# A change to a kernel

A Trainium2 kernel in raw Bass. Each change is traced through the code before it is run; then its result is given, and at the end why.

## The inputs

From the reference program:

~~~python
D_MODEL = 1024
BATCH = 1
SEQ = 2048
DEPTH = 1
DEC_BATCH = 8
DEC_SEQ = 16
PAST_LEN = 1024
CHUNK = 64
N_META = 16
Q_BLOCK = 128
H_A = 8
DH_A = 64
H_I = 4
D_IDX = 64
TOPK_MAX = 256
H_B = 4
DH_B = 64
DV_B = 2 * DH_B
D_MIX = H_A * DH_A + H_B * DV_B
D_FF = 4 * D_MODEL
SPLITS = (H_A * DH_A, DH_A, DH_A, H_I * D_IDX, D_IDX, H_I, H_B * 2 * DH_B, H_B * 2 * DH_B, H_B * DV_B)
D_IN = H_A * DH_A + 2 * DH_A + H_I * D_IDX + D_IDX + H_I + 2 * H_B * 2 * DH_B + H_B * DV_B
EPS = 1e-6
kernel_name = "hybrid_dsa_diffattn_streaming_step"
_drawn_inputs = setup_inputs
def setup_inputs(seed: int = 0) -> dict:
    key = jax.random.key(seed)
    ks = jax.random.split(key, 24)
    f32 = jnp.float32
    nrm = lambda k, s, sc: jax.random.normal(k, s, f32) * sc
    return {
        'x_prompt': nrm(ks[0], (BATCH, SEQ, D_MODEL), 1.0),
        'x_sample': nrm(ks[1], (DEC_BATCH, DEC_SEQ, D_MODEL), 1.0),
        'cache_a_k': nrm(ks[2], (DEPTH, DEC_BATCH, PAST_LEN, DH_A), 1.0),
        'cache_a_v': nrm(ks[3], (DEPTH, DEC_BATCH, PAST_LEN, DH_A), 1.0),
        'cache_a_idx_k': nrm(ks[4], (DEPTH, DEC_BATCH, PAST_LEN, D_IDX), 1.0),
        'cache_b_k': nrm(ks[5], (DEPTH, DEC_BATCH, PAST_LEN, H_B, 2, DH_B), 1.0),
        'cache_b_v': nrm(ks[6], (DEPTH, DEC_BATCH, PAST_LEN, H_B, DV_B), 1.0),
        'meta_tokens': nrm(ks[7], (N_META, D_MODEL), 1.0),
        'attn_norm_g': 1.0 + nrm(ks[8], (DEPTH, D_MODEL), 0.02),
        'w_in': nrm(ks[9], (DEPTH, D_MODEL, D_IN), D_MODEL ** -0.5),
        'idx_k_norm_g': 1.0 + nrm(ks[10], (DEPTH, D_IDX), 0.02),
        'idx_k_norm_b': nrm(ks[11], (DEPTH, D_IDX), 0.02),
        'lambda_q1': nrm(ks[12], (DEPTH, DH_B), 0.1),
        'lambda_k1': nrm(ks[13], (DEPTH, DH_B), 0.1),
        'lambda_q2': nrm(ks[14], (DEPTH, DH_B), 0.1),
        'lambda_k2': nrm(ks[15], (DEPTH, DH_B), 0.1),
        'subln_g': 1.0 + nrm(ks[16], (DEPTH, DV_B), 0.02),
        'w_o': nrm(ks[17], (DEPTH, D_MIX, D_MODEL), D_MIX ** -0.5),
        'mlp_norm_g': 1.0 + nrm(ks[18], (DEPTH, D_MODEL), 0.02),
        'w_up': nrm(ks[19], (DEPTH, D_MODEL, D_FF), D_MODEL ** -0.5),
        'w_down': nrm(ks[20], (DEPTH, D_FF, D_MODEL), D_FF ** -0.5),
        'final_norm_g': 1.0 + nrm(ks[21], (D_MODEL,), 0.02),
    }
def setup_inputs(seed=0):
    import zlib
    import numpy as np
    out = dict(_drawn_inputs(seed))
    spreads = {}
    factors = {'lambda_q2': 8.0,
     'subln_g': 5.308,
     'mlp_norm_g': 3.489,
     'final_norm_g': 7.623,
     'idx_k_norm_b': 2.766}
    for name, (base, spread) in spreads.items():
        noise = np.random.default_rng([zlib.crc32(name.encode()), seed]).standard_normal(out[name].shape)
        drawn = base * np.exp(spread * noise) if base else spread * noise
        out[name] = __import__('jax').numpy.asarray(drawn.astype(out[name].dtype))
    for name, factor in factors.items():
        out[name] = (out[name] * factor).astype(out[name].dtype)
    return out
~~~

## The kernel

This version passes the check below. Parts that the changes do not touch are left out, as marked.

~~~python
from contextlib import ExitStack
from dataclasses import dataclass
import numpy as np
import concourse.bass as bass
from concourse import mybir
F32 = mybir.dt.float32
F32R = mybir.dt.float32r
ALU = mybir.AluOpType
ACT = mybir.ActivationFunctionType
AX = mybir.AxisListType
ds = bass.ds
P = 128
# ... lines 13 to 16 left out
H_A, H_I, H_B, DH, DV_B = 8, 4, 4, 64, 128
# ... lines 18 to 35 left out
HALF = PT // 2
# ... lines 37 to 45 left out
    banks = banks_of(cols)
# ... lines 47 to 49 left out
    NG = len(tgroups)
# ... lines 51 to 55 left out
        def sb(name, shape, dt=F32):
            return ctx.enter_context(nc.sbuf_tensor(tag + name, shape, dt))
        def sem(name):
            sems.append(nc.alloc_semaphore(tag + name))
            return sems[-1]
# ... lines 61 to 79 left out
        idn = sb("idn", [P, P])
# ... lines 81 to 103 left out
        s_tr = sem("s_tr")
# ... lines 105 to 107 left out
        last = NT
# ... lines 109 to 188 left out
            def products(n, par, b):
                a, size = banks[b]
                rows = rows_of(n)
                if after(n, 1):
                    pe.wait_ge(s_z, n * NB + (b + 1 - NB))
                for c in range(DC):
                    mm = chunk(n, par, b, c)
                mm.then_inc(s_acc, 1)
# ... lines 197 to 210 left out
            def transposes(n, part):
                rows = rows_of(n)
                if part == 0:
                    pe.wait_ge(s_slo, n + 1)
                for k, (g, size) in list(enumerate(tgroups))[slice(0, TB) if part == 0 else slice(TB, NG)]:
                    if k >= TB or after(n, 1):
                        pe.wait_ge(s_tz, n * NG + (k + 1 - TB))
                    for q in range(size):
                        tr = pe.transpose(tps[k % TB][:, q, 0:rows],
                                          flat[0:rows, (g + q) * P:(g + q + 1) * P].bitcast(F32),
                                          idn[0:rows, 0:rows])
                    tr.then_inc(s_tr, 1)
# ... lines 223 to 253 left out
            def take(n, tile):
                rows = rows_of(n)
                if after(n, 1):
                    act.wait_ge(s_tst, n * 16)
                for k, (g, size) in enumerate(tgroups):
                    act.wait_ge(s_tr, n * NG + (k + 1))
                    act.activation(tz[:, g:g + size, 0:rows], tps[k % TB][:, 0:size, 0:rows],
                                   ACT.Copy).then_inc(s_tz, 1)
                act.wait_ge(s_tz, n * NG + NG)
                act.dma_start(t_out[:, :, ds(row_of(n), rows)], tz[:, :, 0:rows]).then_inc(s_tst, 16)
# ... lines 264 to 297 left out
            def take(n, par, b):
                rows = rows_of(n)
                a, size = banks[b]
                if b == 0:
                    dve.wait_ge(s_rms, n + 1)
                    if after(n, 1):
                        dve.wait_ge(s_zst, n * 16)
                        dve.wait_ge(s_slo, n)
                dve.wait_ge(s_acc, n * NB + (b + 1))
                dve.tensor_scalar(z[0:rows, a:a + size], acc[b][0:rows, 0:size],
                                  rms[0:rows, par:par + 1], None, ALU.mult).then_inc(s_z, 1)
# ... lines 309 to 348 left out
    for copy in range(2):
# ... lines 350 to 362 left out
    halves = [-(-n // L) for n in n_of]
# ... lines 364 to 375 left out
        def sb(name, shape, dt=F32):
            return ctx.enter_context(nc.sbuf_tensor("q" + name, shape, dt))
        def sem(name):
            sems.append(nc.alloc_semaphore("q" + name))
            return sems[-1]
# ... lines 381 to 390 left out
        S = [sb(f"S{i}", [P, PKEYS]) for i in range(2)]
# ... lines 392 to 428 left out
        early = Relay(rows.tiles, rows.S, rows.v, rows.widths,
                      sb("junk", [P, max(n_of[t] for t in rows.tiles)], mybir.dt.int8),
                      *([sem(f"s_{name}{i}") for i in range(len(rows.tiles))]
                        for name in ("row", "width", "count", "step", "mid")))
# ... lines 433 to 730 left out
def select_step(dve, s_sel, base, k, S, D, table, junk, v, powers, widths, n, given=None, by_sign=lambda h: False,
                at=None):
# ... lines 733 to 810 left out
def picking_plan(sections, act_tiles, act_rows, dve_tiles, dve_rows, lag, early=0):
# ... lines 812 to 898 left out
    for s, (count, slots) in enumerate(sections):
# ... lines 900 to 921 left out
def act_bisect(act, chain, i, h, powers, bounds):
# ... lines 923 to 926 left out
    if h == 0:
        act.wait_ge(chain.s_load[r], 16 * (i // len(chain.S) + 1))
        act.activation(widths[:, :], powers[:, :], ACT.Copy, scale=bounds[:, t:t + 1]).then_inc(chain.s_pick, 1)
# ... lines 930 to 935 left out
    act.activation(step, cnt, ACT.Sign, bias=chain.limits[:, t:t + 1], scale=-1.0).then_inc(chain.s_pick, 1)
    act.wait_ge(chain.s_pick, base + count_step(h, 1) + 2)
    if h == 0:
        act.activation(mid, step, ACT.Copy, scale=widths[:, 1:2]).then_inc(chain.s_pick, 1)
# ... lines 940 to 997 left out
def bytes_of(shape, dt):
    count = 1
    for n in shape[1:]:
        count *= n
    return -(-count * (1 if dt == mybir.dt.int8 else 4) // 32) * 32
class Floor:
    def __init__(self, nc, base):
        self.nc, self.base, self.next, self.top, self.at = nc, base, 0, 0, {}
    def place(self, name, shape, dt=F32):
        size = bytes_of(shape, dt)
        self.at[name] = self.next, size
        tensor = self.nc.alloc_sbuf_tensor_at(name, shape, dt, offset=self.base + self.next)
        self.next += size
        self.top = max(self.top, self.next)
        return tensor
    def start_of(self, name):
        return self.at[name][0]
# ... lines 1015 to 1021 stand in the diff
    blk = [t + 2 for t in tiles]
    nearest = [P * (PT - 1 - t) for t in tiles]
    masked = [t > 0 for t in tiles]
    first_masked = 0 if masked[0] else 1
    halves = [-(-n // L) for n in n_of]
    groups = [-(-b // 4) for b in blk]
    KEYS = n_of[-1]
    XW = blk[-1] * P
    VG = groups[-1]
    NG = TN * JOBS
    SLOPE = SLOPE_A + [s for s in SLOPE_B for _ in range(2)]
    def applied(g):
        return g % JOBS < H_A or g % 2 == 1
    if True:
        def sb(name, shape, dt=F32):
            return floor.place(tag + name, shape, dt)
        def sem(name):
            return new_sem(tag + name)
        FAR = nearest[-1]
        K = sb("K", [P, KM - 1, KEYS], F32R)
        QA = [sb(f"QA{i}", [P, H_A, 2, P], F32R) for i in range(QR)]
        DA = [sb(f"DA{i}", [P, KEYS]) for i in range(2)]
        V = sb("V", [P, blk[-1], VCOLS])
# ... lines 1045 to 1053 stand in the diff
        lv = sb("lv", [P, 8])
        half = sb("half", [P, 4])
        mx = sb("mx", [P, 4, 4])
        sm = sb("sm", [P, 4])
        ri = sb("ri", [P, 4])
        cf = sb("cf", [P, 2])
        fs = sb("fs", [P, 8])
        idn = sb("idn", [P, P])
        LG = psum("LG", [P, 2, L])
        TP = [psum(f"TP{i}", [P, 4, P]) for i in range(2)]
        PV = [psum(f"PV{i}", [P, 512]) for i in range(2)]
# ... lines 1065 to 1067 left out
        s_v = [sem(f"s_v{c}") for c in range(VG)]
# ... lines 1069 to 1081 left out
        s_ex = sem("s_ex")
        s_ri = sem("s_ri")
        s_cf = sem("s_cf")
        s_cb = sem("s_cb")
        s_tr = sem("s_tr")
# ... lines 1087 to 1092 stand in the diff
        s_fo = sem("s_fo")
        s_ft = sem("s_ft")
        s_fc = sem("s_fc")
        s_fs = sem("s_fs")
        def halves_before(g):
            return sum(halves[i // JOBS] for i in range(g))
        def groups_before(g):
# ... lines 1100 to 1105 stand in the diff
            banks, bank_use = [], {}
            def bank(kind, n, free):
                bank_use[kind, n] = len(banks)
                banks.append(free)
            for g in range(NG):
                t, m = divmod(g, JOBS)
# ... lines 1112 to 1120 stand in the diff
        bank_of, bank_use = bank_users()
        def run_sync(sp):
            def keys(t):
# ... lines 1124 to 1128 left out
            def queries(dst, t, first, maps, done):
                load_queries(sp, dst[t % QR][:, :, :, :].bitcast(F32), qT, first, maps // 2, T0 + t, done[t % QR])
            def values(c):
                a, b = 4 * c, min(4 * c + 4, blk[-1])
                sp.dma_start(V[:, a:b, :], kv[a * P:b * P, KCOLS:KV].rearrange("(b p) v -> p b v", p=P))\
                    .then_inc(s_v[c], 16)
# ... lines 1135 to 1137 left out
            first, rest = (slice(0, 1), slice(1, ABLK))
            for part, done in ((first, s_q0), (rest, s_qa[0])):
                for copy in range(2):
                    sp.dma_start(QA[0][copy * DH:(copy + 1) * DH, :, :, :].bitcast(F32)
                                 .rearrange("d (h b) u q -> d h b (u q)", h=2)[:, :, part, :],
                                 qT[T0, :, part, :, :].rearrange("(h d) b u q -> d h b (u q)", h=2)).then_inc(done, 16)
# ... lines 1144 to 1161 left out
            for t in range(TN):
                if t > 0:
                    store(t - 1)
                if t + QR < TN:
                    sp.wait_ge(s_qk, halves_before(t * JOBS + H_A))
                    queries(QA, t + QR, 0, H_A, s_qa)
                    sp.wait_ge(s_qk, halves_before((t + 1) * JOBS))
# ... lines 1169 to 1172 left out
        def run_gpsimd(pool):
            pool.memset(half[:, :], -0.5).then_inc(s_half, 1)
            def load_mask(t):
                if t >= first_masked + 2:
                    pool.wait_ge(s_lx, halves_before((t - 2) * JOBS + H_A))
# ... lines 1178 to 1187 left out
            def inverse_rms(t):
                pool.wait_ge(s_fq, 4 * (t + 1))
# ... lines 1190 to 1201 left out
            for t in range(TN):
                if t == TN - 1:
                    then().prepare(pool)
                inverse_rms(t)
                if first_masked + 2 <= t + 2 < TN:
# ... lines 1207 to 1220 stand in the diff
                if m == 0:
                    pe.wait_ge(s_ka[t], 16)
                if m == (1 if t == 0 else 0):
                    pe.wait_ge(s_qa[t % QR], QDMA * (t // QR + 1))
                if m == H_A:
# ... lines 1226 to 1232 stand in the diff
                    for b in range(k * L, min(k * L + L, n_of[t]), 512):
                        size = min(512, n_of[t] - b)
                        for u in range(2):
# ... lines 1236 to 1276 stand in the diff
                for k in range(2):
                    bank = free_bank()
                    for j in range(4):
                        c = 4 * k + j
                        tr = pe.transpose(bank[:, j, :], O[t % 2][:, c * P:(c + 1) * P], idn[:, :])
                    tr.then_inc(s_ft, 1)
# ... lines 1283 to 1299 stand in the diff
            def softmax(g):
                t = g // JOBS
                act.wait_ge(s_lx, halves_before(g + 1))
                if g >= 4:
                    act.wait_ge(s_ri, (g - 4) // 2 + 1)
                    if (g - 4) % JOBS >= H_A:
                        act.wait_ge(s_cf, combined_before(g - 3 + g % 2))
                k = halves[t] - 1
# ... lines 1308 to 1325 stand in the diff
                if t > 0:
                    act.wait_ge(s_fs, 16 * t)
                for k in range(2):
                    act.wait_ge(s_ft, 2 * t + k + 1)
                    act.activation(OT[:, 4 * k:4 * k + 4, :], TP[bank_use[("f", 2 * t + k)] % 2][:, :, :],
                                   ACT.Copy).then_inc(s_fc, 1)
            softmax(0)
            softmax(1)
            act.wait_ge(s_lam, 2)
            act.activation(lv[:, 2:4], lv[:, 0:2], ACT.Exp).then_inc(s_lam, 1)
            for g in range(NG):
# ... lines 1337 to 1343 stand in the diff
        def run_vector(dve):
            for i in range(XB):
                dve.memset(X[i][:, :], 0.0).then_inc(s_x0, 1)
            dve.wait_ge(s_x0, XB)
            def take(g):
                t, m = divmod(g, JOBS)
                n = n_of[t]
# ... lines 1351 to 1357 stand in the diff
                if m == 0 and picked and t > 0:
                    dve.wait_ge(s_da, t)
                for k in range(halves[t]):
# ... lines 1361 to 1366 left out
                    dve.tensor_tensor_reduce(out=X[g % XB][:, a:b], in0=LG[:, h % 2, 0:b - a], in1=D,
# ... lines 1368 to 1370 left out
            def invert_sums(g):
                i = g % 4
                dve.wait_ge(s_ex, g + 2)
                if g >= 4:
                    dve.wait_ge(s_out, outputs_before(g - 2))
                dve.reciprocal(ri[:, i:i + 2], sm[:, i:i + 2]).then_inc(s_ri, 1)
            def combine(g):
                n = n_of[g // JOBS]
                i, j = g % 4, combined_before(g)
                c = cf[:, j % 2:j % 2 + 1]
                dve.wait_ge(s_ri, g // 2 + 1)
                dve.tensor_scalar(c, sm[:, i:i + 1], lv[:, 5:6], ri[:, i + 1:i + 2], ALU.mult, ALU.mult)\
                    .then_inc(s_cf, 1)
# ... lines 1384 to 1404 stand in the diff
                        dve.wait_ge(s_fq, 4 * t + h)
                    dve.tensor_tensor_reduce(out=OM[:, :], in0=o, in1=o, scale=1.0, scalar=0.0, op0=ALU.mult,
                                             op1=ALU.add, accum_out=fs[:, h:h + 1]).then_inc(s_fq, 1)
            def finish_scale(t):
                dve.wait_ge(s_fr, t + 1)
                for h in range(H_B):
                    o = O[t % 2][:, H_A * DH + h * DV_B:H_A * DH + (h + 1) * DV_B]
# ... lines 1412 to 1419 left out
            take(0)
            take(1)
            take(2)
            dve.wait_ge(s_c, 64)
            for i in range(2):
                dve.tensor_tensor_reduce(out=OM[:, i * DH:(i + 1) * DH], in0=lam4[:, 2 * i, :],
# ... lines 1426 to 1431 left out
            dve.tensor_scalar(gB[:, :], gB[:, :], 1.0 - LAM_INIT, None, ALU.mult).then_inc(s_lam, 1)
            dve.wait_ge(s_lam, 6)
# ... lines 1434 to 1449 stand in the diff
                if m == 0 and t > 0:
                    finish_scale(t - 1)
                if g - NG in (-6, -4, -2, -1):
                    then().low_part(dve, (-6, -4, -2, -1).index(g - NG))
            output(NG - 1)
            finish(TN - 1)
            finish_scale(TN - 1)
        last = (TN - 1) * JOBS
        return Attention(Programs(run_sync, run_gpsimd, run_tensor, run_scalar, run_vector),
                         [LG[:, i, :].rearrange("p (a b) -> p a b", a=2) for i in range(2)]
                         + [TP[i][:, :, :].rearrange("p a b -> p (a b)") for i in range(2)]
                         + [PV[i][:, :] for i in range(2)],
                         idn,
                         (s_lx, halves_before(last + H_A)), (s_qk, halves_before(last + H_A)),
                         (s_qk, halves_before(last + H_A + 3)), (s_qk, halves_before(NG)),
                         (s_lx, halves_before(NG)), (s_out, outputs_before(NG)), (s_fc, 2 * TN), s_fs)
def attend_sample(nc, cache_ka, cache_kb, cache_va, cache_vb, kv, qS, dist, slopes, pick, spread, ident, lambdas,
                  sub_g, oA, oB, oT, hosted, scores, masks, bounds, rows):
    Q = DEC_SEQ
    B = DEC_BATCH
    NB = -(-SKEYS // P)
    XW = NB * P
    GROUPS = -(-NB // 4)
    JOBS = 2 * B
    banks = banks_of(SKEYS)
# ... lines 1475 to 1479 left out
    with ExitStack() as ctx:
        def sb(name, shape, dt=F32):
            return ctx.enter_context(nc.sbuf_tensor("s" + name, shape, dt))
        def sem(name):
            sems.append(nc.alloc_semaphore("s" + name))
            return sems[-1]
        KA = sb("KA", [P, B, SKEYS])
        KB = [sb(f"KB{i}", [P, H_B, SKEYS]) for i in range(2)]
        VA = sb("VA", [P, B, NB, DH])
# ... lines 1489 to 1491 left out
        QB = sb("QB", [P, B, H_B, 2, Q])
        WI = sb("WI", [P, B])
        WS = sb("WS", [P, B // 2, P])
        PK = sb("PK", [P, Q])
        SPr = sb("SPr", [P, B, P], F32R)
        S = sb("S", [P, SKEYS])
# ... lines 1498 to 1500 left out
        X = [sb(f"X{i}", [P, XW]) for i in range(2)]
        PTr = [sb(f"PTr{i}", [P, 4, P]) for i in range(3)]
        OAs = sb("OAs", [P, B, DH])
        OBs = sb("OBs", [P, B, DV_B])
        ZK = X[0][:, 0:KCOLS]
        QI = OBs[:, :, :].rearrange("p b (h i) -> p b h i", i=Q)
        HD = [sb(f"HD{i}", [P, N_META + P * HALF]) for i in range(2)]
        O = KB[1][:, 0, 0:D_MODEL]
        SP = [PTr[i][:, :, :] for i in range(2)]
        R = [X[i][:, 0:SKEYS] for i in range(2)]
# ... lines 1511 to 1513 left out
        OM = KB[0][:, 0, 0:2 * H_B * DV_B].rearrange("p (m e) -> p m e", m=2 * H_B)
# ... lines 1515 to 1526 left out
        ri = sb("ri", [P, 2])
        fs = sb("fs", [P, 8])
        idn = sb("idn", [P, P])
        LG = ctx.enter_context(nc.psum_tensor("sLG", [P, 3 * 512], F32))
        SC = ctx.enter_context(nc.psum_tensor("sSC", [P, 3, 512], F32))
        PV = [ctx.enter_context(nc.psum_tensor(f"sPV{i}", [P, 512], F32)) for i in range(2)]
# ... lines 1533 to 1560 left out
        s_ex = sem("s_ex")
        s_tr = sem("s_tr")
        s_pt = sem("s_pt")
        s_pvg = sem("s_pvg")
        s_ri = sem("s_ri")
        s_out = sem("s_out")
# ... lines 1567 to 1570 left out
        s_fq = sem("s_fq")
# ... lines 1572 to 1581 left out
        on = {"act": Relay(hosted, [sb(f"actS{t}", [P, N_META + P * (t + 1)]) for t in hosted],
                           [sb(f"actv{t}", [P, 8]) for t in hosted], [sb(f"actw{t}", [P, HALVINGS]) for t in hosted],
                           sb("actjunk", [P, N_META + P * (max(hosted) + 1)], mybir.dt.int8),
                           *([sem(f"s_act{name}{t}") for t in hosted]
                             for name in ("load", "width", "count", "step", "mid"))),
              "early": rows}
# ... lines 1588 to 1709 left out
        def _(pe):
            pe.wait_ge(s_id, 32)
            for j in range(5):
                tr = pe.transpose(PV[j // 4][:, (j % 4) * P:(j % 4 + 1) * P], ZK[:, j * P:(j + 1) * P], idn[:, :])
# ... lines 1714 to 1767 left out
                def transposes(k):
                    n = g * GROUPS + k
                    if n >= 3:
                        pe.wait_ge(s_pt, n - 2)
                    else:
                        pe.wait_ge(s_sb, 1)
                    for j in range(4 * k, min(4 * k + 4, NB)):
                        tr = pe.transpose(SC[:, n % 3, (j % 4) * P:(j % 4 + 1) * P],
                                          X[g % 2][:, j * P:(j + 1) * P], idn[:, :])
                    tr.then_inc(s_tr, 1)
                def products(k):
                    n = g * GROUPS + k
                    if k == 0 and g >= 2:
                        pe.wait_ge(s_out, g - 1)
                    pe.wait_ge(s_pt, n + 1)
                    for j in range(4 * k, min(4 * k + 4, NB)):
                        if kind == 0:
                            for h in range(H_B):
                                r = slice(h * 2 * Q, (h + 1) * 2 * Q)
                                mm = pe.matmul(PV[g % 2][r, 0:DV_B], PTr[n % 3][:, j % 4, r],
                                               VB[b % 2][:, j, h * DV_B:(h + 1) * DV_B],
                                               start=(j == 0), stop=(j == NB - 1), tile_position=(0, h * 2 * Q))
                        else:
                            mm = pe.matmul(PV[g % 2][:, 0:DH], PTr[n % 3][:, j % 4, :], VA[:, b, j, :],
                                           start=(j == 0), stop=(j == NB - 1))
                    mm.then_inc(s_pvg, 1)
# ... lines 1794 to 1817 left out
            def softmax(g):
                act.wait_ge(s_nm, g + 1)
                kind = g // B
                act.activation(X[g % 2][:, 0:SKEYS], X[g % 2][:, 0:SKEYS], ACT.Exp,
                               bias=nm[:, g % 2:g % 2 + 1], scale=sl[:, 1 - kind:2 - kind],
                               accum_out=sm[:, g % 2:g % 2 + 1]).then_inc(s_ex, 1)
            def take(g):
                for k in range(GROUPS):
                    if k == 2 and g < B:
                        act_section(act, B + 2 * g)
                    n = g * GROUPS + k
                    size = min(4, NB - 4 * k) * P
                    act.wait_ge(s_tr, n + 1)
                    if n == 0:
                        act.wait_ge(s_dr, 1)
                    if n >= 3:
                        act.wait_ge(s_pvg, n - 2)
                    act.activation(PTr[n % 3][:, :, :].rearrange("p j q -> p (j q)")[:, 0:size],
                                   SC[:, n % 3, 0:size], ACT.Copy).then_inc(s_pt, 1)
# ... lines 1837 to 1872 left out
        def _(dve):
# ... lines 1874 to 1911 left out
            def take(g):
                kind = g // B
                i = g % 2
                dve.wait_ge(s_qk, g + 1)
                if g >= 2:
                    dve.wait_ge(s_tr, GROUPS * (g - 1))
                if kind == 0:
                    dve.tensor_tensor_reduce(out=X[i][:, 0:SKEYS], in0=LG[:, 0:SKEYS], in1=DT[:, :], scale=1.0,
                                             scalar=-3.0e38, op0=ALU.add, op1=ALU.max,
                                             accum_out=mx[:, i:i + 1]).then_inc(s_lx, 1)
                else:
                    dve.tensor_scalar(X[i][:, 0:SKEYS], LG[:, 0:SKEYS], 1.0, -3.0e38, ALU.mult, ALU.max,
                                      accum_out=mx[:, i:i + 1]).then_inc(s_lx, 1)
                dve.wait_ge(s_lx, g + 1)
                dve.tensor_scalar(nm[:, i:i + 1], mx[:, i:i + 1], sl[:, 3 - kind:4 - kind], None, ALU.mult)\
                    .then_inc(s_nm, 1)
            def output(g):
                kind, b = divmod(g, B)
                i = g % 2
                dve.wait_ge(s_ex, g + 1)
                dve.reciprocal(ri[:, i:i + 1], sm[:, i:i + 1]).then_inc(s_ri, 1)
                dve.wait_ge(s_ri, g + 1)
                dve.wait_ge(s_pvg, GROUPS * (g + 1))
                if kind == 0:
                    ins = dve.tensor_scalar(OBs[:, b, :], PV[i][:, 0:DV_B], ri[:, i:i + 1], None, ALU.mult)
                else:
                    ins = dve.tensor_scalar(OAs[:, b, :], PV[i][:, 0:DH], ri[:, i:i + 1], None, ALU.mult)
                ins.then_inc(s_out, 1)
# ... lines 1940 to 2003 left out
def feed_forward(nc, floor, regions, att, new_sem, tag, first, sizes, x, oT, w_o, w_up, w_down, gain, final_g, y,
# ... lines 2005 to 2015 left out
    if True:
        room = {name: [a, b] for name, a, b, names in regions}
        home = {tensor: name for name, a, b, names in regions for tensor in names}
        def sb(name, shape, dt=F32):
            region = room[home.get(name, "spare")]
            floor.next = region[0]
            tensor = floor.place(tag + name, shape, dt)
            region[0] = floor.next
            assert region[0] <= region[1], (name, home.get(name), region)
            return tensor
        def sem(name):
            return new_sem(tag + name)
# ... lines 2028 to 2032 left out
        U_hi = sb("U_hi", [P, FC, MT], F32R)
        U_lo = sb("U_lo", [P, FC, MT], F32R)
        RU = sb("RU", [P, MT])
        H = sb("H", [P, NT2, D_MODEL])
        Y = sb("Y", [P, NT2, D_MODEL])
# ... lines 2038 to 2040 left out
        idn = att.idn
# ... lines 2042 to 2082 left out
        def chain(name, tiles, rows):
            last = [max(tiles[i::rows]) for i in range(rows)]
# ... lines 2085 to 2089 left out
        if hosted:
# ... lines 2091 to 2098 left out
            on = {"act": chain("a", hosted[0], 2), "dve": chain("d", hosted[1], 1)}
            act_plan, dve_plan, closing, closed_in = picking_plan(
                ([(1, 1)] * OW + ([(0, 0), (0, 1), (1, 1), (1, 1)] + [(1, 1), (2, 1)] * 2) * UPS) * len(sizes),
# ... lines 2102 to 2107 stand in the diff
                if what == "bisect":
                    dve_bisect(dve, on[kind], i, h, powers, bd)
                else:
# ... lines 2111 to 2115 left out
        def groups(engine, group):
# ... lines 2117 to 2152 left out
        def load_first(sp):
            sp.wait_ge(*att.heads_taken)
            w_o_pieces(sp, 0)
        def run_sync(sp):
            def group(g, nt, final):
# ... lines 2158 to 2167 left out
                else:
                    for t in range(nt):
                        sp.wait_ge(s_t5, g * NT1 + t + 1)
                        sp.dma_start(y[token(g, t):token(g, t) + P, :], Y[:, t, :]).then_inc(s_ye, 16)
                    sp.wait_ge(s_ye, 16 * nt)
            groups(sp, group)
        def load_o(pool, g, t):
# ... lines 2175 to 2177 left out
            pool.wait_ge(att.stored, 16 * min(g * NT1 + t + 1, HALF))
            pool.dma_start(TR[t % 2][:, :, :], oT[:, :, token(g, t):token(g, t) + P]).then_inc(s_o[t % 2], 16)
        def prepare(pool):
# ... lines 2181 to 2188 left out
            pool.wait_ge(*att.heads_queried)
            load_o(pool, 0, 0)
            load_o(pool, 0, 1)
        def run_gpsimd(pool):
# ... lines 2193 to 2202 left out
            pool.wait_ge(att.stored, 16 * HALF)
# ... lines 2204 to 2206 left out
            def group(g, nt, final):
# ... lines 2208 to 2210 left out
                for t in range(nt):
                    pool.wait_ge(s_sq, g * NT1 + t + 1)
                    pool.tensor_tensor(Y[:, t, :], zero, zero, ALU.add).then_inc(s_y0, 1)
# ... lines 2214 to 2235 left out
        def three(pe, out, stationary, moving, first, last):
            for i, (a, b) in enumerate(((0, 0), (0, 1), (1, 0))):
                for o, m in zip(out, moving):
                    mm = pe.matmul(o, stationary[a], m[b], start=first and i == 0, stop=last and i == 2)
            return mm
        def out_product(pe, g, nt, t, h):
# ... lines 2242 to 2255 left out
            for c in range(DC):
# ... lines 2257 to 2259 left out
                mm = three(pe, [out_bank(g, u)], (A_hi[:, c, tok], A_lo[:, c, tok]),
# ... lines 2261 to 2265 left out
        def run_tensor(pe):
            def group(g, nt, final):
# ... lines 2268 to 2270 left out
                def transposes(t):
                    pe.wait_ge(s_dv, base + h_whole(t, nt))
                    for i in range(2):
                        u = t_at(t, nt) + i
                        if u - 3 > h_whole(t, nt):
                            pe.wait_ge(s_dv, base + (u - 3))
                        for q in range(4):
                            c = 4 * i + q
                            tr = pe.transpose(out_bank(g, u)[:, q * P:q * P + P], H[:, t, c * P:c * P + P], idn[:, :])
                        tr.then_inc(s_dn, 1)
# ... lines 2281 to 2286 left out
                def up_product(k, f, tok, out, whole):
                    for c in range(DC):
                        col = slice(c * F + f * P, c * F + f * P + P)
                        mm = three(pe, out, (W_hi[0][:, col], W_lo[0][:, col]),
# ... lines 2291 to 2305 left out
                def pair(k):
# ... lines 2307 to 2314 left out
                    for quad in quads(nt):
                        for f in range(FC):
                            if quad[0] == 0:
                                pe.wait_ge(s_ul, g * FCS + k * FC + (f + 1 + ONE))
                            for o in quad:
# ... lines 2320 to 2324 left out
                                mm = three(pe, [down_bank(nt, o)], (U_hi[:, f, tok], U_lo[:, f, tok]),
# ... lines 2326 to 2448 left out
        def run_vector(dve):
# ... lines 2450 to 2472 left out
            def group(g, nt, final):
# ... lines 2474 to 2511 left out
                def pair(k):
                    for f in range(FC):
                        c = g * FCS + k * FC + f
                        dve.wait_ge(s_u2, c + 1)
                        dve.tensor_tensor(U_lo[:, f, 0:nt * P], RU[:, 0:nt * P],
                                          U_hi[:, f, 0:nt * P].bitcast(F32), ALU.subtract).then_inc(s_ul, 1)
# ... lines 2518 to 2548 left out
                def output(t):
                    if g == 0 and t == 0:
                        dve.wait_ge(s_gF, 16)
                    dve.wait_ge(s_t4, g * NT1 + t + 1)
                    dve.scalar_tensor_tensor(Y[:, t, :], H[:, t, :], ss[:, 3, t:t + 1], gF[:, :],
                                             ALU.mult, ALU.mult).then_inc(s_t5, 1)
# ... lines 2555 to 2563 left out
def prompt_part(nc, tags, tiles, sizes, kT, kv, qT, masks, dist, ident, lambdas, sub_g, oT, x, w_o, w_up, w_down,
                gain, final_g, y, hosted=(), scores=None, bounds=None):
    sems = []
    with ExitStack() as ctx:
# ... lines 2568 to 2570 left out
        def psum(name, shape):
            return ctx.enter_context(nc.psum_tensor(tags[0] + name, shape, F32))
# ... lines 2573 to 2575 left out
        att = attend_prompt(nc, floor, psum, new_sem, tags[0], tiles, kT, kv, qT, masks, dist, ident, lambdas, sub_g,
                            oT, lambda: entry[0])
        a = tags[0]
        keys, spare = floor.start_of(a + "K"), floor.top
        first_queries, distances = floor.start_of(a + "QA0"), floor.start_of(a + "DA0")
        values = floor.start_of(a + "V")
        early = ["W_raw0", "W_raw1"], ["W_hi0", "W_lo0"], ["A_hi", "A_lo"]
        if hosted:
# ... lines 2584 to 2590 stand in the diff
                       ("queries", first_queries, distances, ["TR0", "TR1"]),
                       ("distances", distances, values, early[0]),
                       ("rows", values, values + 20480, ["H"]),
                       ("rest", values + 20480, spare - 512, ["U_hi", "U_lo", "W_hi1", "W_lo1", "Y", "RU", "gF"]),
                       ("spare", spare, limit, [])]
        mlp, made = feed_forward(nc, floor, regions, att, new_sem, tags[1], tiles[0], sizes, x, oT, w_o, w_up, w_down,
# ... lines 2597 to 2600 left out
        def _(sp):
            att.programs.sync(sp)
# ... lines 2603 to 2620 left out
FIRST = [4, 5, 6]
EARLY = [1, 7, 2, 3]
LATE = [15, 9, 14, 10, 13], [12, 11, 8]
def streaming_step(nc, xT, x, w_keys, w_queries, attn_gain, q_scale, idx_norm, ident, p_dist, s_dist, slopes, pick,
# ... lines 2625 to 2627 left out
    kT = nc.dram_tensor("kT", (P, KM, ROWS), F32).ap()
    qT = nc.dram_tensor("qT", (PT, P, QBLK, 2, P), F32).ap()
# ... lines 2630 to 2632 left out
    masks = nc.dram_tensor("masks", (SEQ, PKEYS), F32).ap()
# ... lines 2634 to 2638 left out
    with ExitStack() as ctx:
        def sb(name, shape):
            return ctx.enter_context(nc.sbuf_tensor("e" + name, shape, F32))
# ... lines 2642 to 2650 left out
def kernel(**inputs):
# ... lines 2652 to 2672 left out
    last = SEQ - P + N_META
# ... lines 2674 to 2719 left out
~~~

## The check

Each version is built for the chip and then run in the instruction-level simulator with its race detector on. The run must end, and the outputs must be finite and agree with the reference within bounds. A version can fail by a data race, a semaphore race, a deadlock, NaN or inf, wrong values, a read of memory that it has not written, or a refusal by the build. The simulator fills memory that was never written with NaN and refuses most reads of bytes that still belong to an earlier tile.

## Change 1, to the kernel above

~~~diff
--- before.py
+++ after.py
@@ -1015,7 +1015,7 @@
 def attend_prompt(nc, floor, psum, new_sem, tag, tiles, kT, kv, qT, masks, dist, ident, lambdas, sub_g, oT, then):
     JOBS = QM - H_I
     L = 1024
-    XB, AHEAD, WARM = 4, 4, 4
+    XB, FIRST, WARM, RING = 4, 4, 4, 4
     T0, TN = tiles[0], len(tiles)
     QR = 2 if T0 == 0 else 1
     n_of = [N_META + P * (t + 1) for t in tiles]
@@ -1045,9 +1045,9 @@
         X = [sb(f"X{i}", [P, XW]) for i in range(XB)]
         QB = [sb(f"QB{i}", [P, 2 * H_B, 2, P], F32R) for i in range(QR)]
         DT = sb("DT", [P, PKEYS - FAR])
-        PTr = [sb(f"PTr{i}", [P, 4, P]) for i in range(3)]
+        PTr = [sb(f"PTr{i}", [P, 4, P]) for i in range(RING)]
+        OM = ES = sb("ES", [P, P])
         O = [sb(f"O{i}", [P, D_MODEL]) for i in range(2)]
-        OM = sb("OM", [P, DV_B])
         OT = sb("OT", [P, DC, P])
         lam4 = OT[:, 0:2, :].rearrange("p c (a d) -> p (c a) d", d=DH)
         gB = sb("gB", [P, DV_B])
@@ -1087,6 +1087,8 @@
         s_pt = sem("s_pt")
         s_pvg = sem("s_pvg")
         s_out = sem("s_out")
+        s_sum = sem("s_sum")
+        s_fold = sem("s_fold")
         s_fq = sem("s_fq")
         s_fe = sem("s_fe")
         s_fr = sem("s_fr")
@@ -1100,6 +1102,14 @@
             return sum(groups[i // JOBS] for i in range(g) if applied(i))
         def outputs_before(g):
             return sum(1 for i in range(g) if applied(i))
+        def place(g, k):
+            if g % JOBS < H_A:
+                return groups_before(g - g % 2) + 2 * k + g % 2
+            return groups_before(g) + k
+        def turned(g):
+            return place(g, groups[g // JOBS] - 1) + 1
+        def folds_before(g):
+            return sum(1 for i in range(0, g, 2) if i % JOBS < H_A)
         def combined_before(g):
             return sum(1 for i in range(g) if not applied(i))
         def bank_users():
@@ -1112,9 +1122,13 @@
                 if m == 2 and t > 0:
                     for k in range(2 * t - 2, 2 * t):
                         bank("f", k, (s_fc, k + 1))
-                if applied(g):
+                if m < H_A:
+                    for k in range(groups[t] if m % 2 == 0 else 0):
+                        for h in (g, g + 1):
+                            bank("p", place(h, k), (s_pt, place(h, k) + 1))
+                elif applied(g):
                     for k in range(groups[t]):
-                        bank("p", groups_before(g) + k, (s_pt, groups_before(g) + k + 1))
+                        bank("p", place(g, k), (s_pt, place(g, k) + 1))
             for k in range(2 * TN - 2, 2 * TN):
                 bank("f", k, (s_fc, k + 1))
             return banks, bank_use
@@ -1207,14 +1221,18 @@
                     load_mask(t + 2)
                     add_distance(t + 2)
         def run_tensor(pe):
-            used = {"banks": 0}
+            used = {"banks": 0, "logits": 0}
             def free_bank():
                 u = used["banks"]
                 if u >= 2:
                     pe.wait_ge(*bank_of[u - 2])
                 used["banks"] += 1
                 return TP[u % 2]
-            def logits(g, some=slice(None)):
+            def logits_until(count):
+                for g in range(used["logits"], min(count, NG)):
+                    logits(g)
+                used["logits"] = max(used["logits"], min(count, NG))
+            def logits(g):
                 t, m = divmod(g, JOBS)
                 if g == 0:
                     pe.wait_ge(s_q0, 32)
@@ -1226,7 +1244,7 @@
                     pe.wait_ge(s_kb[t], 16)
                     pe.wait_ge(s_qb[t % QR], QDMA * (t // QR + 1))
                 q, km = (QA[t % QR][:, m], 0) if m < H_A else (QB[t % QR][:, m - H_A], 1 + m - H_A)
-                for k in range(halves[t])[some]:
+                for k in range(halves[t]):
                     h = halves_before(g) + k
                     if h >= 2:
                         pe.wait_ge(s_lx, h - 1)
@@ -1236,41 +1254,73 @@
                             mm = pe.matmul(LG[:, h % 2, b - k * L:b - k * L + size], q[:, u, :], K[:, km, b:b + size],
                                            start=(u == 0), stop=(u == 1))
                     mm.then_inc(s_qk, 1)
+            def fold(g):
+                f = folds_before(g)
+                pe.wait_ge(s_sum, f + 1)
+                pe.transpose(PV[g // 2 % 2][:, P:2 * P], ES[:, :], idn[:, :]).then_inc(s_fold, 1)
+            def apply_pair(g):
+                t, m = divmod(g, JOBS)
+                pv = PV[g // 2 % 2]
+                def transposes(h, k):
+                    if k == 0:
+                        pe.wait_ge(s_ex, h + 1)
+                    bank = free_bank()
+                    for j in range(4 * k, min(4 * k + 4, blk[t])):
+                        tr = pe.transpose(bank[:, j - 4 * k, :], X[h % XB][:, j * P:(j + 1) * P], idn[:, :])
+                    tr.then_inc(s_tr, 1)
+                def products(k):
+                    if m == 0:
+                        pe.wait_ge(s_v[k], 16)
+                    if k == 0 and g >= 4:
+                        pe.wait_ge(s_out, outputs_before(g - 2))
+                    pe.wait_ge(s_pt, place(g + 1, k) + 1)
+                    last = min(4 * k + 4, blk[t]) - 1
+                    for j in range(4 * k, last + 1):
+                        for r in range(2):
+                            mm = pe.matmul(pv[r * DH:(r + 1) * DH, 0:P], V[:, j, 0:DH],
+                                           PTr[place(g + r, k) % RING][:, j - 4 * k, :],
+                                           start=(j == 0), stop=(j == blk[t] - 1), tile_position=(0, r * DH))
+                            if j == last:
+                                mm.then_inc(s_pvg, 1)
+                for h in (g, g + 1):
+                    transposes(h, 0)
+                logits_until(g + 4)
+                if groups[t] == 1 and m > 0:
+                    fold(g - 2)
+                for k in range(1, groups[t]):
+                    for h in (g, g + 1):
+                        transposes(h, k)
+                    if k == 1 and m > 0:
+                        fold(g - 2)
+                    products(k - 1)
+                logits_until(g + 5)
+                products(groups[t] - 1)
             def apply(g):
                 t, m = divmod(g, JOBS)
-                if m < H_A:
-                    pe.wait_ge(s_ex, g + 1)
-                    a, size = 0, DH
-                else:
-                    pe.wait_ge(s_cb, combined_before(g))
-                    a, size = DH + (m - H_A) // 2 * DV_B, DV_B
-                done = outputs_before(g)
-                pv = PV[done % 2]
+                pe.wait_ge(s_cb, combined_before(g))
+                a = DH + (m - H_A) // 2 * DV_B
+                pv = PV[g // 2 % 2]
                 def transposes(k):
                     bank = free_bank()
                     for j in range(4 * k, min(4 * k + 4, blk[t])):
                         tr = pe.transpose(bank[:, j - 4 * k, :], X[g % XB][:, j * P:(j + 1) * P], idn[:, :])
                     tr.then_inc(s_tr, 1)
                 def products(k):
-                    n = groups_before(g) + k
-                    if g % JOBS == 0:
-                        pe.wait_ge(s_v[k], 16)
-                    if k == 0 and done >= 2:
-                        pe.wait_ge(s_out, done - 1)
+                    n = place(g, k)
+                    if k == 0:
+                        pe.wait_ge(s_out, outputs_before(g - 3))
                     pe.wait_ge(s_pt, n + 1)
                     for j in range(4 * k, min(4 * k + 4, blk[t])):
-                        mm = pe.matmul(pv[:, 0:size], PTr[n % 3][:, j - 4 * k, :], V[:, j, a:a + size],
+                        mm = pe.matmul(pv[:, 0:DV_B], PTr[n % RING][:, j - 4 * k, :], V[:, j, a:a + DV_B],
                                        start=(j == 0), stop=(j == blk[t] - 1))
                     mm.then_inc(s_pvg, 1)
-                early = g + AHEAD < NG and groups[t] > 1
                 transposes(0)
+                if m == H_A + 1:
+                    fold(g - 3)
                 for k in range(1, groups[t]):
                     transposes(k)
-                    if k == 1 and early:
-                        logits(g + AHEAD, slice(0, 1))
                     products(k - 1)
-                if g + AHEAD < NG:
-                    logits(g + AHEAD, slice(1, None) if early else slice(None))
+                logits_until(g + 5)
                 products(groups[t] - 1)
             def finish(t):
                 pe.wait_ge(s_fo, t + 1)
@@ -1283,17 +1333,19 @@
             pe.wait_ge(s_x0, 1)
             for i in range(WARM):
                 pe.matmul(PV[0][:, :], X[0][:, 0:P], X[0][:, 0:512], start=True, stop=True)
-            for g in range(AHEAD):
-                logits(g)
+            logits_until(FIRST - 1)
             pe.wait_ge(s_c, 64)
             for g in range(NG):
                 t = g // JOBS
                 if g % JOBS == 2 and t > 0:
                     finish(t - 1)
-                if applied(g):
-                    apply(g)
-                elif g + AHEAD < NG:
-                    logits(g + AHEAD)
+                if g % JOBS >= H_A:
+                    if applied(g):
+                        apply(g)
+                    else:
+                        logits_until(g + (4 if g % JOBS == H_A and halves[t] > 2 else 5))
+                elif g % 2 == 0:
+                    apply_pair(g)
             then().first_product(pe)
             finish(TN - 1)
         def run_scalar(act):
@@ -1308,18 +1360,29 @@
                 act.activation(X[g % XB][:, 0:n_of[t]], X[g % XB][:, 0:n_of[t]], ACT.Exp,
                                bias=mx[:, g % 4, k:k + 1], scale=-1.0,
                                accum_out=sm[:, g % 4:g % 4 + 1]).then_inc(s_ex, 1)
+            def copy(g, k):
+                t = g // JOBS
+                n = place(g, k)
+                size = min(4, blk[t] - 4 * k)
+                act.wait_ge(s_tr, n + 1)
+                if n >= RING:
+                    act.wait_ge(s_pvg, n - RING + 1)
+                act.activation(PTr[n % RING][:, 0:size, :], TP[bank_use[("p", n)] % 2][:, 0:size, :],
+                               ACT.Copy).then_inc(s_pt, 1)
+            def take_pair(g):
+                t = g // JOBS
+                for k in range(max(groups[t], 3)):
+                    if k in (1, 2) and g + 1 + k < NG:
+                        softmax(g + 1 + k)
+                    if k < groups[t]:
+                        copy(g, k)
+                        copy(g + 1, k)
             def take(g):
                 t = g // JOBS
                 for k in range(groups[t] if applied(g) else 0):
                     if k == 2 and g + 2 < NG:
                         softmax(g + 2)
-                    n = groups_before(g) + k
-                    size = min(4, blk[t] - 4 * k)
-                    act.wait_ge(s_tr, n + 1)
-                    if n >= 3:
-                        act.wait_ge(s_pvg, n - 2)
-                    act.activation(PTr[n % 3][:, 0:size, :], TP[bank_use[("p", n)] % 2][:, 0:size, :],
-                                   ACT.Copy).then_inc(s_pt, 1)
+                    copy(g, k)
                 if (groups[t] <= 2 or not applied(g)) and g + 2 < NG:
                     softmax(g + 2)
             def finish(t):
@@ -1337,7 +1400,10 @@
                 t, m = divmod(g, JOBS)
                 if m == 2 and t > 0:
                     finish(t - 1)
-                take(g)
+                if m >= H_A:
+                    take(g)
+                elif m % 2 == 0:
+                    take_pair(g)
                 if g - NG in (-7, -5, -3, -1):
                     then().high_part(act, (g - NG + 7) // 2)
             finish(TN - 1)
@@ -1351,7 +1417,7 @@
                 i = g % 4
                 if g >= XB:
                     if applied(g - XB):
-                        dve.wait_ge(s_tr, groups_before(g - XB + 1))
+                        dve.wait_ge(s_tr, turned(g - XB))
                     else:
                         dve.wait_ge(s_cb, combined_before(g - XB + 1))
                 picked = m < H_A and masked[t]
@@ -1384,21 +1450,33 @@
                 dve.wait_ge(s_cf, j + 1)
                 x = X[(g + 1) % XB][:, 0:n]
                 dve.scalar_tensor_tensor(x, x, c, X[g % XB][:, 0:n], ALU.mult, ALU.add).then_inc(s_cb, 1)
+            def sum_up(g):
+                f = folds_before(g)
+                dve.wait_ge(s_pvg, turned(g + 1))
+                if g % JOBS == 0 and g > 0:
+                    dve.wait_ge(s_fq, 4 * (g // JOBS))
+                if f > 0:
+                    dve.wait_ge(s_fold, f)
+                dve.tensor_copy(ES[:, :], PV[g // 2 % 2][:, 0:P]).then_inc(s_sum, 1)
             def output(g):
                 t, m = divmod(g, JOBS)
-                done = outputs_before(g)
-                i = g % 4 if m < H_A else g % 4 - 1
                 dve.wait_ge(s_ri, g // 2 + 1)
-                dve.wait_ge(s_pvg, groups_before(g + 1))
+                if m < H_A:
+                    i, a, size, b = g % 4, m * DH, DH, P + m % 2 * DH
+                    dve.wait_ge(s_fold, folds_before(g - g % 2) + 1)
+                else:
+                    i, a, size, b = g % 4 - 1, H_A * DH + (m - H_A) // 2 * DV_B, DV_B, 0
+                    dve.wait_ge(s_pvg, turned(g))
                 if m == 0 and t > 1:
                     dve.wait_ge(s_ft, 2 * (t - 1))
-                a, size = (m * DH, DH) if m < H_A else (H_A * DH + (m - H_A) // 2 * DV_B, DV_B)
-                dve.tensor_scalar(O[t % 2][:, a:a + size], PV[done % 2][:, 0:size], ri[:, i:i + 1], None,
+                dve.tensor_scalar(O[t % 2][:, a:a + size], PV[g // 2 % 2][:, b:b + size], ri[:, i:i + 1], None,
                                   ALU.mult).then_inc(s_out, 1)
             def finish(t):
                 dve.wait_ge(s_out, outputs_before((t + 1) * JOBS))
                 if t > 0:
                     dve.wait_ge(s_fr, t)
+                dve.wait_ge(s_sum, folds_before((t + 1) * JOBS))
+                dve.wait_ge(s_fold, folds_before((t + 1) * JOBS))
                 for h in range(H_B):
                     o = O[t % 2][:, H_A * DH + h * DV_B:H_A * DH + (h + 1) * DV_B]
                     if h > 0:
@@ -1434,16 +1512,21 @@
             for g in range(NG):
                 t, m = divmod(g, JOBS)
                 first = m >= H_A and halves[t] > 1
+                if m % 2 == 0 and 0 < m <= H_A:
+                    sum_up(g - 2)
                 if m % 2 == 0 and first:
                     invert_sums(g)
                     combine(g)
+                if m % 2 == 1 and 0 < m - 1 <= H_A:
+                    output(g - 3)
+                    output(g - 2)
                 if g + 3 < NG:
                     take(g + 3)
                 if m % 2 == 0 and not first:
                     invert_sums(g)
                     if m >= H_A:
                         combine(g)
-                if g > 0 and applied(g - 1):
+                if g > 0 and (m - 1) % JOBS > H_A and applied(g - 1):
                     output(g - 1)
                 if m == 0 and t > 0:
                     finish(t - 1)
@@ -2102,6 +2185,8 @@
                 len(hosted[0]), 2, len(hosted[1]), 1, 3)
         def act_section(act, section):
             for i, h in act_plan[section] if hosted else ():
+                if i == 0 and h == 0:
+                    act.wait_ge(att.stored, 16 * HALF)
                 act_bisect(act, on["act"], i, h, powers, bd)
         def dve_section(dve, section):
             for kind, i, what, h in dve_plan[section] if hosted else ():
@@ -2584,7 +2669,7 @@
             regions = [("keys", keys, first_queries, early[2] + ["gF", "aw0", "aw1", "dw0"]),
                        ("queries", first_queries, first_queries + 8192, ["TR0", "TR1"]),
                        ("rows", first_queries + 8192, first_queries + 38528, ["H", "aS0", "aS1"]),
-                       ("rest", first_queries + 38528, spare - 512, ["U_hi", "U_lo", "W_hi1", "W_lo1", "Y"]),
+                       ("rest", first_queries + 38528, spare - 512, ["U_hi", "U_lo", "W_hi1", "W_lo1", "Y", "ajunk"]),
                        ("spare", spare, limit, [])]
         else:
             regions = [("keys", keys, first_queries, early[1] + early[2]),
~~~

### Trace

1. Hunks in order.
- Constants: `AHEAD` goes, `FIRST` and `RING = 4` come.
- SBUF: `PTr` gets four slots, and `OM = ES` shares [P, P].
- Semaphores: `s_sum`, `s_fold`.
- Helpers: `place`, `turned`, `folds_before`. Bank order is now pairwise.
- Tensor program: `logits_until`, `fold`, `apply_pair`, a changed `apply`.
- Scalar program: `copy`, `take_pair`.
- Vector program: `turned`, `sum_up`, `output`, `finish`, a new loop order.
- Feed-forward: `act_section` waits on `att.stored`, and "ajunk" moves to "rest".

2. Counts. JOBS is 16 (8 A heads, 8 B maps). For pair 0 with 3 groups, PE transposes (0,0),(1,0),(0,1),(1,1),(0,2),(1,2), and `place` gives 0,1,2,3,4,5. `take_pair` copies in that order. `products(k)` increments at `j == last`, first r=0, then r=1, so `s_pvg` follows the same numbering. `bank_users` lists `for h in (g, g + 1)` inside k, and "f" banks come before job m==2, as PE calls `finish(t - 1)` before `apply_pair`. TP parity therefore matches. In `apply`, m=9 starts at `groups_before(9)`, which equals 8 × groups within a tile. Closed.

3. PTr. Copy n waits `s_pvg >= n - RING + 1`, so the product that used slot n-4 is complete. Does this block PE? Copies of group k need products(k-2), and PE issues transposes(k) after products(k-2). PE products wait for `place(g + 1, k) + 1`, which covers both copies. No cycle.

4. Product operands. `V[:, j, 0:DH]` is 128×64 stationary and PTr is 128×128 moving, both F32 in SBUF. Output is partitions 64r..64r+63, columns 0..127, with `tile_position=(0, r * DH)` matching the output start. Does the second head's `start` clear the first's bits? The Trainium skill puts a zero region at bank × quadrants written: r=0 owns quadrants 0–1 and r=1 owns 2–3. They stay separate.

5. Fold. `sum_up(g)` waits `turned(g + 1)`, copies PV columns 0:P into ES, and PE transposes ES into columns P:2P of that same bank. The transpose clears accumulation bits there, but the sums are finished. At `fold(g - 2)` the open pair uses the other parity of `g // 2`; at m=9, fold(6) writes PV[1] while job 9 uses PV[0]. Layout: ES partition r·64+d, column query, becomes query × (r·64+d), and `output` reads `b = P + m % 2 * DH`. Values are right.

6. PV reuse and collisions. Pair g waits `outputs_before(g - 2)`: pair 4 waits 2, covering jobs 0 and 1. Job 9 waits `outputs_before(6)`, pair 4's heads; job 11 waits 8, pair 6's heads; job 13 waits for 9. Pair 16 waits `outputs_before(14)`, covering 13, the last on PV[0]. Vector reads before the fold precede `s_sum`, and reads after it follow `s_fold`. Bank conflicts are excluded.

7. ES shared with OM. The lambda reductions write OM before the loop, and the vector queue then waits `s_lam, 6`. `sum_up` waits for the prior fold. `finish` waits all `s_sum` and `s_fold` of its tile, then writes OM; `sum_up(16)` waits `s_fq >= 4`, all four reductions of `finish(0)`. All 128×128 entries of ES are written before the transpose. Holds.

8. Deadlock over start-up and steady pairs. `logits_until(3)` issues 0..2, and pair 0 adds 3 after its first transposes. Vector loop 0 takes 3, so softmax(3) in `take_pair(0)` can run. take(4) needs `turned(0)`, and PE reaches those transposes without take(4). In pair g, logits(g+3) needs take(g+3) in vector loop g, behind only sum_up(g-2), whose products are already issued. logits(g+4) with three halves needs the first half of take(g+4), in loop g+1 after output(g-2), output(g-1); their fold was issued at k==1. With one group, the fold precedes `logits_until(g + 5)` too. No loop.

9. The seam at m=8. fold(6) comes only in job 9, while vector loop 9 does output(6), output(7) before take(12). With three halves, logits(12) at m=8 would need take(12)'s first half: would that hang? The line `4 if g % JOBS == H_A and halves[t] > 2 else 5` stops at logits 11. With two halves logits(12) needs only take(11), in loop 8. Job 9 issues the fold ahead of `logits_until(14)`.

10. Later jobs. Job 11's logits(15) third half needs take(15) in loop 12, after invert(12) and combine(12), which need softmax(13); ACT does that in take(11) after copies of groups 0 and 1, and PE has issued every transpose by then. invert(12) needs output(9), from loop 10. Job 15's logits(19) needs take(19), placed in loop 16 before output(15). PE `finish(0)` at 18 depends on loop 16 only. Softmax numbers run 0,1, then 2..9 by pairs, then g+2 through 17, and `take_pair(16)` gives 18,19; each once, in order.

11. Vector waits. Outputs run 0,1 at loop 3 through 6,7 at loop 9, then 9, 11, 13, and 15 at loop 16. invert(4) wants two outputs, invert(10) eight, invert(18) `outputs_before(16)`; each precedes it. `ri` slots are rewritten only afterwards. The O guard at m==0 (`s_ft`) still precedes m=1.

12. "ajunk". Taking the hosted part as tiles 0–7 (KEYS 1040, VCOLS 576, PKEYS 2064), bytes from `first_queries` are: QA 16384, DA 8320, V 20736, X 18432, QB 16384, DT 4160, PTr 8192, ES 512, O 8192, OT 4096, gB 512, small ones 256, idn 512; total 106688. "rest" is 106176−38528 = 67648, formerly 65600. Its old members are multiples of 512, so at most 65536. ajunk for 2064 columns takes 2080: 67616 fits, 32 spare. "spare" starts 2048 later but sheds 2080.

13. ajunk's bytes then fall on OT and small attention tensors. Who still reads them? The wait `att.stored, 16 * HALF` follows the last OT store, which follows all the attention's readers. The plan's first entry being (0, 0) is in omitted lines. That store needs ACT's own finish, already issued in program order.

14. Tiles 8–15: K 74304 (with KM−1 = 9), QA 8192, DA 16512, V 39168, X 34816, QB 8192, DT 8256, PTr 8192, ES 512, O 8192, OT 4096, gB/small/idn 1280, total 211712. Usable is about 212992. `limit`, the base and the spare tensors are omitted, so about 1.2 KiB of room cannot be confirmed. Sharing ES with OM avoids a further 512 bytes.

15. Weighing. No ordering or value fault was found. The residual risk is the build's space in tiles 8–15, then the omitted plan order. The riskiest new access is ACT writing ajunk over OT, closed by `act.wait_ge(att.stored, 16 * HALF)`; next is the fold into a live bank's columns, closed by `pe.wait_ge(s_sum, f + 1)`. The forecast is a pass.

Verdict before the run: it passes the check (chance of passing: 80 in 100).

### Result

The version passed the check. It also gave the right result on a Trainium2 chip.

## Why change 1 passed

A near version failed with a data race:

~~~text
RaceCondition: Single-core race (core 0)
WRITE(fajunk_7767) without proper synchronization with prior op READ(pOT_7727) that updates ps_fs to 128, but this WRITE only waited on ps_fs >= 112 since its last clear or decrement (26 increments before that are not counted). The prior op is SDMA packets on HWDGE queue of SP (qSPDynamicHW) engines 0,1,2,3,4,5,6,7,8,9,10,11,12,13,14,15 (#358 on engine 0).
[cut]
~~~

From that version to this one:

~~~diff
--- before.py
+++ after.py
@@ -1344,5 +1344,5 @@
                         apply(g)
                     else:
-                        logits_until(g + 5)
+                        logits_until(g + (4 if g % JOBS == H_A and halves[t] > 2 else 5))
                 elif g % 2 == 0:
                     apply_pair(g)
@@ -2186,4 +2186,6 @@
         def act_section(act, section):
             for i, h in act_plan[section] if hosted else ():
+                if i == 0 and h == 0:
+                    act.wait_ge(att.stored, 16 * HALF)
                 act_bisect(act, on["act"], i, h, powers, bd)
         def dve_section(dve, section):
~~~

The change moves "ajunk", ACT's int8 scratch, from "spare" into "rest", whose bytes overlap attention buffers. One is `OT`, which the SP queue's store to `oT` still reads after ACT has gone on.

ACT's own attention code does not cover that last store. Before refilling `OT`, `finish(t)` does `act.wait_ge(s_fs, 16 * t)`. At the last tile, t = 7, that is 112, which proves only that the first seven stores have finished. The eighth takes `s_fs` to 128.

The near version shows this exactly. Its message names a write of `fajunk`, a prior read of `pOT` by an SP-queue DMA that "updates ps_fs to 128", and a writer that "only waited on ps_fs >= 112". The lines that answer it are `if i == 0 and h == 0:` and `act.wait_ge(att.stored, 16 * HALF)`: 16 × 8 = 128, ahead of the first `act_bisect`. The other differing line, at m = 8, limits how far PE runs ahead with logits in a tile of more than two halves, against the hang asked about in step 9; it touches neither `ajunk` nor `OT`, and the message says nothing of it.

The rule is a DMA skill rule: only the full semaphore count shows that a transfer has landed, and the message shows that the detector applies it. In the kernel before the change, "ajunk" was not listed in "rest"; by `home.get(name, "spare")` it lay in "spare", outside `OT`. That the guarded step runs first rests on the left-out `picking_plan`; the passing run agrees.

The trace in hindsight. The forecast was right. Steps 12 and 13 decided it: ajunk lands on `OT`, and the `att.stored` wait of 128 closes it. The trace did not derive the 112 that ACT already holds from `16 * t` at t = 7.



Recounted: 106688 bytes, 67648 for "rest", 67616 used with 32 spare, and 211712 for tiles 8–15 all add up. These rest on guesses: `VCOLS` 576, KM − 1 = 9, the hosted part being tiles 0–7, and old members in multiples of 512.

The result settles that the build found room and that no race was reported with the wait in place. The plan order in step 13 and `limit` in step 14 remain unseen.

To carry over. When a scratch buffer is moved onto bytes that a DMA store still reads, check that its first writer waits for the last store's full count. A wait that guards an earlier reuse, such as `16 * t`, stops one store short.
